# Pooling mixer, gated recurrence and product-key expert layer in one block

A Trainium2 kernel in Tile, and a series of changes to it. Each change is traced through the code, then its result is given.

The kernel runs one block over 512 tokens of width 1024: four groups of windowed pooling, a layer norm, a convolution and linear-recurrence mixer, then a product-key expert layer. Matmuls in the large projections use three products of high and low F32R parts, which `split` makes with a ScalarE copy and a subtract on VectorE or GpSimd. Weights stream through the three-slot `wraw` tag, PSUM results use eight slots of tag `bank`, and activations sit in pools that open and close as the phases change. Beside the four pooling groups, `ada` multiplies twelve 512-column pieces of `w_ada_2` by `cact`, and `ada_fin` sums them over partitions with a matmul and stores them to `ada_d`. Semaphores come from tracked reads and writes of each tile, and a slot is handed on when every access of its earlier tile is finished.

## The inputs

The reference program's inputs, by name, type and shape:

~~~text
x: float32 [1, 512, 1024]
ln_g: float32 [1, 1024]
ln_b: float32 [1, 1024]
pool_w_in: float32 [1, 1024, 4096]
pool_w_grp: float32 [1, 4, 512, 512]
pool_scale: float32 [1, 2048]
pool_w_out: float32 [1, 2048, 1024]
nsa_w_in: float32 [0, 1024, 3632]
nsa_cmp_pos_k: float32 [0, 32, 64]
nsa_cmp_w1_k: float32 [0, 2048, 256]
nsa_cmp_w2_k: float32 [0, 256, 64]
nsa_cmp_pos_v: float32 [0, 32, 64]
nsa_cmp_w1_v: float32 [0, 2048, 256]
nsa_cmp_w2_v: float32 [0, 256, 64]
nsa_w_out: float32 [0, 1024, 1024]
c_2: float32 [1, 1024]
w_ada_2: float32 [1, 1024, 6144]
b_ada_2: float32 [1, 6144]
norm1_g_2: float32 [1, 1024]
w_in_2: float32 [1, 1024, 2560]
conv_a_w_2: float32 [1, 3, 512]
conv_b_w_2: float32 [1, 4, 512]
conv_b_b_2: float32 [1, 512]
w_r_2: float32 [1, 8, 64, 64]
b_r_2: float32 [1, 8, 64]
w_i_2: float32 [1, 8, 64, 64]
b_i_2: float32 [1, 8, 64]
lru_lambda_2: float32 [1, 8, 64]
gn_a_2: float32 [1, 512]
gn_b_2: float32 [1, 512]
w_out_2: float32 [1, 1024, 1024]
norm2_g_2: float32 [1, 1024]
w_q_2: float32 [1, 1024, 1024]
sub_keys_2: float32 [1, 8, 2, 128, 64]
expert_u_2: float32 [1, 16384, 1024]
expert_v_2: float32 [1, 16384, 1024]
final_g_2: float32 [1024]
~~~

## The kernel

This version passes the check below.

~~~python
from contextlib import ExitStack
import numpy as np
import concourse.bass as bass
import concourse.tile as tile
from concourse import mybir
F32 = mybir.dt.float32
F32R = mybir.dt.float32r
BF = mybir.dt.bfloat16
I32 = mybir.dt.int32
U32 = mybir.dt.uint32
AF = mybir.ActivationFunctionType
OP = mybir.AluOpType
AX = mybir.AxisListType
PSUM = bass.MemoryType.PSUM
T, D, P = 512, 1024, 128
NT, KD = T // P, D // P
ALPHA = 2.0 ** 0.25
LN_EPS, EPS = 1e-5, 1e-6
WINDOWS = (2, 4, 8, 16)
NG = 1
RA = 21
GB = 1
def body(tc, a):
    nc = tc.nc
    with ExitStack() as outer:
        _body(tc, nc, a, outer)
def _body(tc, nc, a, outer):
    V, S, G, PE = nc.vector, nc.scalar, nc.gpsimd, nc.tensor
    pers = outer.enter_context(tc.tile_pool(name="pers", bufs=1))
    ps = outer.enter_context(tc.tile_pool(name="ps", bufs=8, space=PSUM))
    front = ExitStack()
    act = front.enter_context(tc.tile_pool(name="act", bufs=4, side="right"))
    wp = outer.enter_context(tc.tile_pool(name="wp", bufs=3))
    tiny = outer.enter_context(tc.tile_pool(name="tiny", bufs=2))
    def bank(name="bank"):
        return ps.tile([P, 512], F32, name=name, tag="bank")
    def split(hi, lo, src, pool=False):
        S.activation(hi, src, AF.Copy)
        if pool:
            G.tensor_tensor(lo, src, hi.bitcast(F32), op=OP.subtract)
        else:
            V.tensor_tensor(lo, src, hi.bitcast(F32), op=OP.subtract)
    nload = [0, 1 << 30]
    def wload(src, shape):
        raw = wp.tile([P, 1024], F32, name="wraw", tag="wraw", bufs=3)
        nc.sync.dma_start(raw.rearrange("p (a b) -> p a b", a=shape), src)
        hi = wp.tile([P, 1024], F32R, name="whi", tag="whi")
        lo = wp.tile([P, 1024], F32R, name="wlo", tag="wlo")
        nload[0] += 1
        split(hi, lo, raw, nload[0] % nload[1] == 0)
        r = lambda t: t.rearrange("p (a b) -> p a b", a=shape)
        return r(hi), r(lo)
    def wcols(w, c0, n):
        return wload(w[:, c0:c0 + n].rearrange("(k p) c -> p k c", p=P), KD)
    def mm3(out, l, r, first, last):
        PE.matmul(out, lhsT=l[0], rhs=r[0], start=first, stop=False)
        PE.matmul(out, lhsT=l[0], rhs=r[1], start=False, stop=False)
        PE.matmul(out, lhsT=l[1], rhs=r[0], start=False, stop=last)
    def r4(name, shape=(P, D), dt=F32):
        return pers.tile(list(shape), dt, name=name, tag="r4", bufs=4)
    ya = [r4(f"ya{t}") for t in range(NT)]
    xv = a["x"].rearrange("b (n p) d -> p (b n) d", p=P)
    for t in range(NT):
        nc.sync.dma_start(ya[t], xv[:, t, :])
    ident = pers.tile([P, P], F32, name="ident")
    ii = pers.tile([P, P], F32, name="ii")
    G.iota(ii, pattern=[[1, P]], base=0, channel_multiplier=-1, allow_small_or_imprecise_dtypes=True)
    V.tensor_scalar(ident, ii, 0.0, None, op0=OP.is_equal)
    ones = pers.tile([P, 1], F32, name="ones")
    V.memset(ones, 1.0)
    rcnt = pers.tile([P, 16], F32, name="rcnt")
    for i in range(16):
        V.memset(rcnt[:, i:i + 1], 1.0 / (i + 1))
    blk = pers.tile([P, P], F32, name="blk")
    V.memset(blk, 0.0)
    for s in range(2):
        V.memset(blk[s * 64:(s + 1) * 64, s * 64:(s + 1) * 64], 1.0 / 64)
    p1 = ExitStack()
    front2 = ExitStack()
    xp = p1.enter_context(tc.tile_pool(name="xp", bufs=1))
    sm = front2.enter_context(tc.tile_pool(name="sm", bufs=7, side="right"))
    sp_ = p1.enter_context(tc.tile_pool(name="sp_", bufs=3))
    adp = p1.enter_context(tc.tile_pool(name="adp", bufs=1))
    xT = xp.tile([P, KD, T], F32, name="xT")
    def act_tiles():
        return ([act.tile([P, 2, T], F32R, name="ah", tag="ah") for _ in range(4)],
                [act.tile([P, 2, T], F32R, name="al", tag="al") for _ in range(4)])
    def at(pair, k):
        return pair[0][k // 2][:, k % 2, :], pair[1][k // 2][:, k % 2, :]
    xh = xp.tile([P, 4, 2, T], F32R, name="xh")
    xl = xp.tile([P, 4, 2, T], F32R, name="xl")
    xhl = ([xh[:, i] for i in range(4)], [xl[:, i] for i in range(4)])
    for k in range(KD):
        b = bank()
        for t in range(NT):
            PE.transpose(b[:, t * P:(t + 1) * P], ya[t][:, k * P:(k + 1) * P], ident)
        h, l = at(xhl, k)
        S.activation(h, b, AF.Copy)
        V.tensor_tensor(l, b, h.bitcast(F32), op=OP.subtract)
        S.activation(xT[:, k, :], b, AF.Copy)
    col = {}
    vin = pers.tile([P, P], F32, name="vin")
    V.memset(vin, 0.0)
    row = 0
    for name in ("c_2", "pool_scale", "norm1_g_2", "conv_a_w_2", "conv_b_w_2", "conv_b_b_2",
                 "b_r_2", "b_i_2", "lru_lambda_2", "gn_a_2", "gn_b_2"):
        n = int(np.prod(a[name].shape)) // P
        src = bass.AP(tensor=a[name].tensor, offset=a[name].offset, ap=[[P, n], [1, P]])
        nc.sync.dma_start(vin[row:row + n, :], src)
        col[name] = (row, n)
        row += n
    cols = pers.tile([P, P], F32, name="cols")
    def cv(name, i=0, n=1):
        return cols[:, col[name][0] + i:col[name][0] + i + n]
    w_in = a["pool_w_in"][0]
    def z_group(g, other=()):
        r = []
        for c in range(4):
            next(iter(other), None)
            w = wcols(w_in, 2048 + (g * 4 + c) * P, P)
            b = bank()
            for k in range(KD):
                mm3(b, (w[0][:, k], w[1][:, k]), at(xhl, k), k == 0, k == KD - 1)
            r.append(sm.tile([P, T], F32, name="sz", tag="sz", bufs=5))
            S.activation(r[c], b, AF.Silu)
        return r
    def x_group(g, xg):
        w_ = WINDOWS[g]
        for q in range(4):
            src = xT[:, 2 * q:2 * q + 2, :]
            cur, step = src, 1
            while step < w_:
                nxt = sp_.tile([P, 2, T], F32, name="sw", tag="sw")
                V.tensor_tensor(nxt[:, :, step:], cur[:, :, step:], cur[:, :, :T - step], op=OP.add)
                S.activation(nxt[:, :, :step], cur[:, :, :step], AF.Copy)
                cur, step = nxt, 2 * step
            e = sp_.tile([P, 2, T], F32, name="xe", tag="sw")
            V.scalar_tensor_tensor(e, cur, 1.0 / w_, src, op0=OP.mult, op1=OP.subtract)
            n = w_ - 1
            V.tensor_tensor(e[:, :, :n], cur[:, :, :n], rcnt[:, None, :n].to_broadcast([P, 2, n]), op=OP.mult)
            V.tensor_tensor(e[:, :, :n], e[:, :, :n], src[:, :, :n], op=OP.subtract)
            split(xg[0][q], xg[1][q], e)
            yield
    def m_group(g, xg):
        r = []
        for c in range(4):
            w = wcols(w_in, g * 512 + c * P, P)
            b = bank()
            for k in range(KD):
                mm3(b, (w[0][:, k], w[1][:, k]), at(xg, k), k == 0, k == KD - 1)
            h = sm.tile([P, T], F32R, name="sh", tag="sh")
            l = sm.tile([P, T], F32R, name="sl", tag="sl")
            split(h, l, b)
            r.append((h, l))
        return r
    def gate_group(g, mhl, sz):
        r = []
        for half in range(2):
            w = wload(a["pool_w_grp"][0, g, :, half * 256:(half + 1) * 256].rearrange("(k p) c -> p k c", p=P), 4)
            for cc in range(2):
                d = half * 2 + cc
                b = bank()
                for k in range(4):
                    s = slice(cc * P, (cc + 1) * P)
                    mm3(b, (w[0][:, k, s], w[1][:, k, s]), mhl[k], k == 0, k == 3)
                f = sz[d]
                V.scalar_tensor_tensor(f, b, cv("pool_scale", g * 4 + d), f, op0=OP.mult, op1=OP.mult)
                h = sm.tile([P, T], F32R, name="sh", tag="sh")
                l = sm.tile([P, T], F32R, name="sl", tag="sl")
                split(h, l, f)
                r.append((h, l))
        return r
    def y_group(g, ghl):
        for n in range(2):
            ws = []
            for kk in range(2):
                r0 = g * 512 + kk * 256
                ws.append(wload(a["pool_w_out"][0, r0:r0 + 256, n * 512:(n + 1) * 512]
                                .rearrange("(k p) c -> p k c", p=P), 2))
            for t in range(NT):
                b = bank()
                for k in range(4):
                    w = ws[k // 2]
                    s = slice(t * P, (t + 1) * P)
                    mm3(b, (ghl[k][0][:, s], ghl[k][1][:, s]), (w[0][:, k % 2], w[1][:, k % 2]), k == 0, k == 3)
                o = ya[t][:, n * 512:(n + 1) * 512]
                if g == 0:
                    V.scalar_tensor_tensor(o, o, ALPHA, b, op0=OP.mult, op1=OP.add)
                else:
                    V.tensor_tensor(o, o, b, op=OP.add)
                if n:
                    yield t
    ada_d = tc.dram_tile([6 * D], F32, name="ada_d")
    def ada(j):
        acc = adp.tile([P, 512], F32, name="acc", tag="acc", bufs=4)
        for k in range(KD):
            raw = adp.tile([P, 512], F32, name="araw", tag="araw", bufs=2)
            nc.sync.dma_start(raw, a["w_ada_2"][0, k * P:(k + 1) * P, j * 512:(j + 1) * 512])
            if k == 0:
                V.tensor_scalar(acc, raw, cact[:, 0:1], None, op0=OP.mult)
            else:
                V.scalar_tensor_tensor(acc, raw, cact[:, k:k + 1], acc, op0=OP.mult, op1=OP.add)
        return acc
    def ada_fin(j, acc):
        r = adp.tile([P, 512], F32, name="araw", tag="araw", bufs=2)
        nc.sync.dma_start(r[0:1, :], a["b_ada_2"][:, j * 512:(j + 1) * 512])
        b = bank()
        PE.matmul(b[0:1, :], lhsT=ones, rhs=acc, start=True, stop=True)
        V.tensor_tensor(r[0:1, :], r[0:1, :], b[0:1, :], op=OP.add)
        nc.sync.dma_start(ada_d[j * 512:(j + 1) * 512].rearrange("(o d) -> o d", o=1), r[0:1, :])
    sz = z_group(0)
    b = bank()
    PE.transpose(b[:, :P], vin, ident)
    V.tensor_copy(cols, b[:, :P])
    cact = pers.tile([P, KD], F32, name="cact")
    S.activation(cact, cv("c_2", 0, KD), AF.Silu)
    xg = act_tiles()
    list(x_group(0, xg))
    nload[1] = 2
    accs = {}
    for g in range(4):
        mhl = m_group(g, xg)
        ghl = gate_group(g, mhl, sz)
        if g < 3:
            xg = act_tiles()
            sz = z_group(g + 1, x_group(g + 1, xg))
        for j in list(accs):
            ada_fin(j, accs.pop(j))
        if g < 3:
            for j in range(4 * g, 4 * g + 4):
                accs[j] = ada(j)
            for _ in y_group(g, ghl):
                pass
    p1.close()
    y_last = y_group(3, ghl)
    epst = pers.tile([P, 1], F32, name="epst")
    V.memset(epst, EPS)
    c15 = pers.tile([P, 1], F32, name="c15")
    V.memset(c15, 1.5)
    def rsqrt1(v, scale, eps):
        new = lambda nm: tiny.tile([P, 1], F32, name=nm, tag=nm)
        w, s, q, r = new("rw"), new("rs"), new("rq"), new("rr")
        V.tensor_scalar(w, v, scale, eps, op0=OP.mult, op1=OP.add)
        S.activation(s, w, AF.Sqrt)
        V.reciprocal(s, s)
        V.tensor_tensor(q, s, s, op=OP.mult)
        V.tensor_tensor(q, q, w, op=OP.mult)
        V.tensor_scalar(q, q, -0.5, 1.5, op0=OP.mult, op1=OP.add)
        V.tensor_tensor(r, s, q, op=OP.mult)
        return r
    def bcast_row(dst, src):
        nc.sync.dma_start(dst, bass.AP(tensor=src.tensor, offset=src.offset, ap=[[0, P], [1, D]]))
    def rms(t, xn):
        ss = tiny.tile([P, 1], F32, name="ss", tag="ss")
        S.activation(xn, ya[t], AF.Square, accum_out=ss)
        r = rsqrt1(ss, 1.0 / D, EPS)
        S.activation(xn, ya[t], AF.Identity, scale=r)
    def norm_T(pool, xn, t, which, put):
        for kk in range(2):
            b = bank()
            for k in range(4):
                kd = kk * 4 + k
                src = xn[:, kd * P:(kd + 1) * P]
                if which:
                    src = xn.rearrange("p (c k) -> p k c", k=KD)[:, kd]
                PE.transpose(b[:, k * P:(k + 1) * P], src, ident)
            f = pool.tile([P, 4, P], F32, name="nf", tag="nf")
            for k in range(4):
                kd = kk * 4 + k
                m, s = mod[:, which, kd:kd + 1], acol[:, 3 * which * KD + kd:3 * which * KD + kd + 1]
                if kk:
                    V.tensor_scalar(f[:, k, :], b[:, k * P:(k + 1) * P], m, s, op0=OP.mult, op1=OP.add)
                else:
                    S.activation(f[:, k, :], b[:, k * P:(k + 1) * P], AF.Identity, bias=s, scale=m)
            put(f, t, kk)
    p2b = ExitStack()
    yp = p2b.enter_context(tc.tile_pool(name="yp", bufs=1, reuse_waits="tile"))
    p2 = ExitStack()
    tp = p2.enter_context(tc.tile_pool(name="tp", bufs=2, reuse_waits="tile"))
    rp = p2.enter_context(tc.tile_pool(name="rp", bufs=1, reuse_waits="tile"))
    vin2 = rp.tile([P, P], F32, name="vin2")
    V.memset(vin2, 0.0)
    nc.sync.dma_start(vin2[:24, :], ada_d[:3 * D].rearrange("(r c) -> r c", c=P))
    n2 = rp.tile([P, KD], F32, name="n2")
    nc.sync.dma_start(n2, a["norm2_g_2"][0].rearrange("(p k) -> p k", k=KD))
    acol = pers.tile([P, 48], F32, name="acol")
    nc.sync.dma_start(acol[:, 24:40].rearrange("p (j k) -> p j k", j=2),
                      ada_d[3 * D:5 * D].rearrange("(j p k) -> p j k", j=2, k=KD))
    mod = pers.tile([P, 2, KD], F32, name="mod")
    lng = rp.tile([P, D], F32, name="lng")
    lnb = rp.tile([P, D], F32, name="lnb")
    g1r = yp.tile([P, D], F32, name="g1r")
    bcast_row(lng, a["ln_g"])
    bcast_row(lnb, a["ln_b"])
    bcast_row(g1r, ada_d[2 * D:3 * D])
    h1 = act_tiles()
    def put1(f, t, kk):
        for i in range(2):
            h, l = h1[0][2 * kk + i], h1[1][2 * kk + i]
            split(h[:, :, t * P:(t + 1) * P], l[:, :, t * P:(t + 1) * P], f[:, 2 * i:2 * i + 2, :])
    xns = {}
    def ln_tile(t):
        y = ya[t]
        st = tiny.tile([P, 2, 6], F32, name="st", tag="st")
        for n in range(2):
            V.bn_stats(st[:, n, :], y[:, n * 512:(n + 1) * 512])
        mv = tiny.tile([P, 2], F32, name="mv", tag="mv")
        V.bn_aggr(mv, st)
        r = rsqrt1(mv[:, 1:2], 1.0, LN_EPS)
        nb = tiny.tile([P, 1], F32, name="nb", tag="nb")
        V.scalar_tensor_tensor(nb, mv[:, 0:1], -1.0, r, op0=OP.mult, op1=OP.mult)
        S.activation(y, y, AF.Identity, bias=nb, scale=r)
        V.tensor_tensor(y, y, lng, op=OP.mult)
        V.tensor_tensor(y, y, lnb, op=OP.add)
        xns[t] = tp.tile([P, D], F32, name="xn", tag="xn")
        rms(t, xns[t])
    def mods():
        b = bank()
        PE.transpose(b[:, :P], vin2, ident)
        V.tensor_copy(acol[:, :24], b[:, :24])
        for i in range(2):
            V.tensor_scalar(mod[:, i], acol[:, (3 * i + 1) * KD:(3 * i + 2) * KD], 1.0, None, op0=OP.add)
            V.tensor_tensor(mod[:, i], mod[:, i], n2 if i else cv("norm1_g_2", 0, KD), op=OP.mult)
    for t in range(NT):
        next(y_last)
        if t == 2:
            mods()
        if t >= 2:
            norm_T(tp, xns[t - 2], t - 2, 0, put1)
        ln_tile(t)
    front2.close()
    cp = p2.enter_context(tc.tile_pool(name="cp", bufs=16, reuse_waits="tile"))
    lam = cv("lru_lambda_2", 0, 4)
    q4 = lambda n: tiny.tile([P, 4], F32, name=n, bufs=1)
    e4, s4, s2_, p4, m4 = q4("e4"), q4("s4"), q4("s24"), q4("p4"), q4("m4")
    V.scalar_tensor_tensor(m4, lam, -1.0, lam, op0=OP.mult, op1=OP.min)
    S.activation(e4, m4, AF.Exp)
    V.tensor_scalar(p4, e4, 2.0, None, op0=OP.add)
    V.reciprocal(p4, p4)
    V.tensor_tensor(s4, e4, p4, op=OP.mult)
    V.tensor_tensor(s2_, s4, s4, op=OP.mult)
    V.memset(p4, 1.0 / 19)
    for d in (17, 15, 13, 11, 9, 7, 5, 3, 1):
        V.tensor_tensor(p4, p4, s2_, op=OP.mult)
        V.tensor_scalar(p4, p4, 1.0 / d, None, op0=OP.add)
    V.tensor_tensor(p4, p4, s4, op=OP.mult)
    V.tensor_scalar(m4, lam, -1.0, 0.0, op0=OP.mult, op1=OP.max)
    V.scalar_tensor_tensor(p4, p4, 2.0, m4, op0=OP.mult, op1=OP.add)
    sp4 = q4("sp4")
    V.tensor_scalar(sp4, p4, 4.0, None, op0=OP.mult)
    wri = rp.tile([P, 2, 4, P], F32, name="wri")
    G.memset(wri, 0.0)
    for i, name in enumerate(("w_r_2", "w_i_2")):
        for s in range(2):
            nc.sync.dma_start(wri[s * 64:(s + 1) * 64, i, :, s * 64:(s + 1) * 64],
                              a[name][0].rearrange("(c s) i j -> s i c j", s=2)[s])
    def f(name):
        return cp.tile([P, T], F32, name=name, tag="f")
    H = T // 2
    def zstart(sec, c):
        return wcols(a["w_in_2"][0], sec * 512 + c * P, P), bank()
    def zhalf(z, h):
        w, b = z
        for k in range(KD):
            o = slice(h * H, (h + 1) * H)
            x = at(h1, k)
            mm3(b[:, o], (w[0][:, k], w[1][:, k]), (x[0][:, o], x[1][:, o]), k == 0, k == KD - 1)
    def zchunk(sec, c):
        w, b = zstart(sec, c)
        for k in range(KD):
            mm3(b, (w[0][:, k], w[1][:, k]), at(h1, k), k == 0, k == KD - 1)
        return b
    def conv(dst, src, name, K, c, first=None):
        w = lambda k: cv(name, k * 4 + c)
        if first is None:
            V.tensor_scalar(dst, src, w(K - 1), None, op0=OP.mult)
        else:
            V.tensor_scalar(dst, src, w(K - 1), first, op0=OP.mult, op1=OP.add)
        for j in range(1, K):
            V.scalar_tensor_tensor(dst[:, j:], src[:, :T - j], w(K - 1 - j), dst[:, j:], op0=OP.mult, op1=OP.add)
    def headnorm(y, dst, gname, c):
        sq = f("sq")
        S.activation(sq, y, AF.Square)
        def fin():
            b = bank()
            PE.matmul(b, lhsT=blk, rhs=sq, start=True, stop=True)
            r, q = f("hr"), f("hq")
            S.activation(r, b, AF.Ln, bias=epst)
            S.activation(r, r, AF.Exp, scale=-0.5)
            S.activation(q, r, AF.Square)
            V.scalar_tensor_tensor(q, b, EPS, q, op0=OP.add, op1=OP.mult)
            V.tensor_scalar(q, q, -0.5, 1.5, op0=OP.mult, op1=OP.add)
            V.tensor_tensor(r, r, q, op=OP.mult)
            V.scalar_tensor_tensor(y, y, cv(gname, c), r, op0=OP.mult, op1=OP.mult)
            split(dst[0], dst[1], y)
        return fin
    yT = [[yp.tile([P, T], F32R, name=f"yh{i}") for i in range(8)],
          [yp.tile([P, T], F32R, name=f"yl{i}") for i in range(8)]]
    def gates(c, zr, xr):
        br, bi = bank(), bank()
        PE.matmul(br, lhsT=wri[:, 0, c], rhs=xr, start=True, stop=True)
        PE.matmul(bi, lhsT=wri[:, 1, c], rhs=xr, start=True, stop=True)
        return br, bi
    def lru(c, br, bi, xr, ge):
        r, i_ = f("r"), f("i")
        S.activation(r, br, AF.Sigmoid, bias=cv("b_r_2", c))
        S.activation(i_, bi, AF.Sigmoid, bias=cv("b_i_2", c))
        S.activation(r, r, AF.Tanh, scale=sp4[:, c:c + 1])
        s_, w_, q = f("s_"), f("w_"), f("q")
        V.tensor_scalar(w_, r, 1e-30, None, op0=OP.max)
        S.activation(s_, w_, AF.Ln)
        S.activation(s_, s_, AF.Exp, scale=-0.5)
        S.activation(q, s_, AF.Square)
        V.tensor_tensor(q, q, w_, op=OP.mult)
        S.activation(q, q, AF.Identity, bias=c15, scale=-0.5)
        V.tensor_tensor(s_, s_, r, op=OP.mult)
        V.tensor_tensor(s_, s_, q, op=OP.mult)
        S.activation(w_, r, AF.Identity, bias=1.0)
        V.reciprocal(w_, w_)
        V.scalar_tensor_tensor(s_, s_, 2.0, w_, op0=OP.mult, op1=OP.mult)
        S.activation(r, r, AF.Identity, bias=1.0, scale=-1.0)
        V.tensor_tensor(r, r, w_, op=OP.mult)
        V.tensor_tensor(i_, i_, xr, op=OP.mult)
        V.tensor_tensor(s_, s_, i_, op=OP.mult)
        V.tensor_tensor_scan(i_, r, s_, 0.0, op0=OP.mult, op1=OP.add)
        V.tensor_tensor(i_, i_, ge, op=OP.mult)
        return headnorm(i_, (yT[0][4 + c], yT[1][4 + c]), "gn_b_2", c)
    zr_, xr_, ge_ = {}, {}, {}
    def have_r(c, b):
        zr = f("zr")
        xr_[c] = f("xr")
        S.activation(zr, b, AF.Copy)
        conv(xr_[c], zr, "conv_b_w_2", 4, c, cv("conv_b_b_2", c))
    def have_g(c, b):
        ge_[c] = f("ge")
        S.activation(ge_[c], b, AF.Gelu_apprx_tanh)
    nload[1] = 2
    zs = [zstart(*o) for o in ((3, 0), (4, 0), (3, 1))]
    zhalf(zs[0], 0)
    norm_T(tp, xns[2], 2, 0, put1)
    zhalf(zs[1], 0)
    norm_T(tp, xns[3], 3, 0, put1)
    zhalf(zs[2], 0)
    for z in zs:
        zhalf(z, 1)
    have_r(0, zs[0][1])
    have_g(0, zs[1][1])
    have_r(1, zs[2][1])
    gg = gates(0, None, xr_[0])
    have_g(1, zchunk(4, 1))
    fins = [lru(0, *gg, xr_[0], ge_[0])]
    for c in range(4):
        gc, cx = f("gc"), f("cx")
        S.activation(gc, zchunk(1, c), AF.Copy)
        if c < 3:
            gg = gates(c + 1, None, xr_[c + 1])
        b = zchunk(2, c)
        V.tensor_tensor(gc, gc, b, op=OP.mult)
        conv(cx, gc, "conv_a_w_2", 3, c)
        b = zchunk(0, c)
        V.tensor_tensor(cx, cx, b, op=OP.mult)
        fins.append(headnorm(cx, (yT[0][c], yT[1][c]), "gn_a_2", c))
        fins.pop(0)()
        if c < 2:
            have_r(c + 2, zchunk(3, c + 2))
        if c < 3:
            lf = lru(c + 1, *gg, xr_[c + 1], ge_[c + 1])
        if c < 2:
            have_g(c + 2, zchunk(4, c + 2))
        if c < 3:
            fins.pop(0)()
            fins.append(lf)
    korder = (0, 1, 2, 4, 5, 6, 7, 3)
    def wout(n, kk):
        return wload(a["w_out_2"][0, kk * 512:(kk + 1) * 512, n * 256:(n + 1) * 256]
                     .rearrange("(k p) c -> p k c", p=P), 4)
    def omm(b, ws, t, k):
        w = ws[k // 4]
        s = slice(t * P, (t + 1) * P)
        mm3(b, (yT[0][k][:, s], yT[1][k][:, s]), (w[0][:, k % 4], w[1][:, k % 4]), k == korder[0], k == korder[-1])
    def oadd(b, t, n, w=256):
        tmp = op_.tile([P, w], F32, name="ot", tag=f"ot{w}")
        o = slice(n * w, (n + 1) * w)
        V.tensor_tensor(tmp, b, g1r[:, o], op=OP.mult)
        G.tensor_tensor(ya[t][:, o], ya[t][:, o], tmp, op=OP.add)
    bs = [bank() for _ in range(NT)]
    ws = [wout(0, 0), wout(0, 1)]
    for k in korder[:6]:
        for t in range(NT):
            omm(bs[t][:, :256], ws, t, k)
    fins.pop(0)()
    for k in korder[6:]:
        for t in range(NT):
            omm(bs[t][:, :256], ws, t, k)
    p2.close()
    front.close()
    hp = outer.enter_context(tc.tile_pool(name="hp", bufs=1, side="right", reuse_waits="tile"))
    selp = outer.enter_context(tc.tile_pool(name="selp", bufs=NT, side="right", reuse_waits="tile"))
    p2c = ExitStack()
    tp = p2c.enter_context(tc.tile_pool(name="tp3", bufs=2, side="right", reuse_waits="tile"))
    op_ = p2c.enter_context(tc.tile_pool(name="op_", bufs=3, side="right", reuse_waits="tile"))
    ws = {kk: wout(1, kk) for kk in (1, 0)}
    for t in range(NT):
        for k in korder:
            omm(bs[t][:, 256:], ws, t, k)
        oadd(bs[t], t, 0, 512)
    h2 = [hp.tile([P, KD, T], F32R, name=n) for n in ("h2h", "h2l")]
    h2k = lambda k: (h2[0][:, k, :], h2[1][:, k, :])
    hrow = {}
    def rowload(src):
        r = tp.tile([P, D], F32, name="rowp", tag="rowp", bufs=1)
        bcast_row(r, src)
        return r
    def put2(f, t, kk):
        split(h2[0][:, kk * 4:kk * 4 + 4, t * P:(t + 1) * P], h2[1][:, kk * 4:kk * 4 + 4, t * P:(t + 1) * P], f)
    def norm2(t):
        xns[t] = tp.tile([P, D], F32, name="xn", tag="xn")
        rms(t, xns[t])
        if t < NG:
            hrow[t] = hp.tile([P, D], F32, name=f"hrow{t}")
            G.tensor_tensor(hrow[t], xns[t], rowload(a["norm2_g_2"]), op=OP.mult)
            r = rowload(ada_d[4 * D:5 * D])
            G.tensor_scalar(r, r, 1.0, None, op0=OP.add)
            G.tensor_tensor(hrow[t], hrow[t], r, op=OP.mult)
            G.tensor_tensor(hrow[t], hrow[t], rowload(ada_d[3 * D:4 * D]), op=OP.add)
    bs = [bank() for _ in range(NT)]
    torder = list(range(NG, NT)) + list(range(NG))
    x2_d = tc.dram_tile([NT, P, D], F32, name="x2_d")
    ws = [wout(2, kk) for kk in range(2)]
    for t in torder:
        for k in korder:
            omm(bs[t][:, :256], ws, t, k)
    ws = [wout(3, kk) for kk in range(2)]
    for i, t in enumerate(torder):
        for k in korder:
            omm(bs[t][:, 256:], ws, t, k)
        oadd(bs[t], t, 1, 512)
        nc.sync.dma_start(x2_d[t], ya[t])
        norm2(t)
        if i >= 2:
            norm_T(tp, xns[torder[i - 2]], torder[i - 2], 1, put2)
    p2b.close()
    dn = outer.enter_context(tc.tile_pool(name="dn", bufs=2, reuse_waits="tile"))
    p3 = ExitStack()
    kp = p3.enter_context(tc.tile_pool(name="kp", bufs=1, reuse_waits="tile"))
    kn = wp.tile([P, 8, 2, 64], F32, name="kn", tag="wraw", bufs=3)
    nc.sync.dma_start(kn, a["sub_keys_2"][0].rearrange("h c n d -> n h c d"))
    kT = kp.tile([P, 8, 256], F32, name="kT")
    G.memset(kT, 0.0)
    def keys():
        for hh in range(2):
            b = bank()
            for h in range(4):
                PE.transpose(b[:, h * P:(h + 1) * P], kn[:, hh * 4 + h].rearrange("n c d -> n (c d)"), ident)
            for s in range(2):
                S.activation(kT[s * 64:(s + 1) * 64, hh * 4:hh * 4 + 4, s * P:(s + 1) * P],
                             b[s * 64:(s + 1) * 64, :].rearrange("p (h n) -> p h n", h=4), AF.Copy)
    NEG = -3.4e38
    def wq(h):
        return wload(a["w_q_2"][0, :, h * P:(h + 1) * P].rearrange("(p k) c -> p k c", k=KD), KD)
    def qpart(w, b, ts):
        o = slice(ts[0] * P, (ts[-1] + 1) * P)
        for k in range(KD):
            x = h2k(k)
            mm3(b[:, o], (w[0][:, k], w[1][:, k]), (x[0][:, o], x[1][:, o]), k == 0, k == KD - 1)
    def scores(h, qb):
        qT = kp.tile([P, T], F32, name="qT", tag="qT", bufs=2)
        S.activation(qT, qb, AF.Copy)
        sc_ = r4("sc", (P, 8, P))
        for tt in range(2):
            b = bank()
            for t in range(2):
                PE.matmul(b[:, t * 256:(t + 1) * 256], lhsT=qT[:, (tt * 2 + t) * P:(tt * 2 + t + 1) * P],
                          rhs=kT[:, h], start=True, stop=True)
            sc = sc_[:, tt * 4:tt * 4 + 4, :]
            S.activation(sc, b.rearrange("p (c n) -> p c n", n=P), AF.Copy)
            for j in range(4):
                t = tt * 2 + j // 2
                if t >= NG:
                    top16(t, 2 * h + j % 2, sc[:, j, :])
        for t in range(NG):
            nc.sync.dma_start(sc_d[t, :, 2 * h:2 * h + 2, :], sc_[:, 2 * t:2 * t + 2, :])
    def top16(t, hc, src):
        tmp = kp2.tile([P, P], F32, name="tmpk", tag="tmpk", bufs=2)
        m0, m1 = top[t][:, hc, 0:8], top[t][:, hc, 8:16]
        V.max(out=m0, in_=src)
        V.match_replace(out=tmp, in_to_replace=m0, in_values=src, imm_value=NEG)
        V.max(out=m1, in_=tmp)
        V.max_index(out=ti[t][:, hc, 0:8], in_max=m0, in_values=src)
        V.max_index(out=ti[t][:, hc, 8:16], in_max=m1, in_values=tmp)
    sc_d = tc.dram_tile([NG, P, 16, P], F32, name="sc_d")
    ND = T - NG * P
    U, W = a["expert_u_2"][0], a["expert_v_2"][0]
    hd = lambda k: tuple(x[:, k, NG * P:] for x in h2)
    gl = {}
    def stage_a(i):
        uh = dn.tile([P, KD, P], F32R, name="uh", tag="uh")
        ul = dn.tile([P, KD, P], F32R, name="ul", tag="ul")
        ut = dn.tile([P, KD, P], F32, name="ut", tag="ut", bufs=1)
        if i < RA:
            raw = wp.tile([P, D], F32, name="uraw", tag="wraw", bufs=3)
            nc.sync.dma_start(raw, U[i * P:(i + 1) * P, :])
            for kk in range(2):
                b = bank()
                for k in range(4):
                    PE.transpose(b[:, k * P:(k + 1) * P], raw.rearrange("e (c k) -> e k c", k=KD)[:, kk * 4 + k], ident)
                fl = lambda x: x[:, kk * 4:kk * 4 + 4].rearrange("p k e -> p (k e)")
                S.activation(fl(uh), b, AF.Copy)
                S.activation(fl(ut), b, AF.Copy)
                G.tensor_tensor(fl(ul), fl(ut), fl(uh).bitcast(F32), op=OP.subtract)
        else:
            raw = wp.tile([P, 4, 256], F32, name="uraw", tag="wraw", bufs=3)
            for q in range(4):
                nc.sync.dma_start(raw[32 * q:32 * q + 32],
                                  U[i * P:(i + 1) * P, q * 256:(q + 1) * 256].rearrange("(a r) d -> r a d", a=4))
            V.transpose(out=ut.rearrange("p k (a r) -> p a k r", a=4), in_=raw.rearrange("p a (c k) -> p a k c", k=KD))
            split(uh, ul, ut)
        b = bank()
        for k in range(KD):
            mm3(b[:, :ND], (uh[:, k], ul[:, k]), hd(k), k == 0, k == KD - 1)
        gl[i] = dn.tile([P, ND], F32, name="gl", tag="gl", bufs=RA + 2)
        S.activation(gl[i], b[:, :ND], AF.Gelu)
    TB = 32
    NB = ND // TB
    g_d = tc.dram_tile([NB, P, P, TB], F32, name="g_d")
    outp = {}
    def stage_v(i):
        if i == 0:
            for t in range(ND // P):
                for n in range(2):
                    outp[t, n] = bank(f"o{t}{n}")
        if i % 4 == 0:
            stage_v.G = gsp.tile([P, NB, 4, TB], F32, name="gt", tag="gt", bufs=2)
            nc.sync.dma_start(stage_v.G.rearrange("j b i t -> j b (i t)"),
                              g_d[:, :, i:i + 4, :].rearrange("b j i t -> j b (i t)"))
        w = gl.pop(i)
        V.tensor_tensor(w.rearrange("p (b t) -> p b t", t=TB), w.rearrange("p (b t) -> p b t", t=TB),
                        stage_v.G[:, :, i % 4, :], op=OP.mult)
        wh = dn.tile([P, ND], F32R, name="wh", tag="wh")
        wl = dn.tile([P, ND], F32R, name="wl", tag="wl")
        split(wh, wl, w)
        vh, vl = wload(W[i * P:(i + 1) * P, :].rearrange("p (o d) -> p o d", o=1), 1)
        for t in range(ND // P):
            s = slice(t * P, (t + 1) * P)
            for n in range(2):
                o = slice(n * 512, (n + 1) * 512)
                mm3(outp[t, n], (wh[:, s], wl[:, s]), (vh[:, 0, o], vl[:, 0, o]), i == 0, i == P - 1)
    na = 0
    def run_a(n):
        nonlocal na
        for _ in range(n):
            if na < RA:
                stage_a(na)
                na += 1
    nload[1] = 1
    wqs = [wq(h) for h in range(2)]
    qbs = [bank() for h in range(2)]
    qpart(wqs[0], qbs[0], (1, 2))
    norm_T(tp, xns[torder[2]], torder[2], 1, put2)
    qpart(wqs[1], qbs[1], (1, 2))
    norm_T(tp, xns[torder[3]], torder[3], 1, put2)
    keys()
    for h in range(2):
        qpart(wqs[h], qbs[h], (3,))
        qpart(wqs[h], qbs[h], (0,))
    p2c.close()
    p3b = ExitStack()
    kp2 = p3b.enter_context(tc.tile_pool(name="kp2", bufs=1, side="right", reuse_waits="tile"))
    top = [kp2.tile([P, 16, 16], F32, name=f"top{t}") for t in range(NT)]
    ti = [kp2.tile([P, 16, 16], U32, name=f"ti{t}") for t in range(NT)]
    last = None
    for h in range(8):
        if h >= 2:
            w = wq(h)
            b = bank()
            qpart(w, b, (0, 1, 2, 3))
        else:
            b = qbs[h]
        if last:
            scores(*last)
        if h % 2:
            run_a(1)
        last = (h, b)
    offs = []
    for k in range(16):
        offs.append(sum(16 // (j + 1) for j in range(k)))
    offt = pers.tile([P, 16], BF, name="offt")
    doff = pers.tile([P, 16], BF, name="doff")
    io16 = pers.tile([P, 16], BF, name="io16")
    for k in range(16):
        G.memset(offt[:, k:k + 1], float(offs[k]))
        G.memset(doff[:, k:k + 1], float(offs[k] - (offs[k - 1] if k else 0)))
        G.memset(io16[:, k:k + 1], float(k))
    def topk(t):
        if t < NG:
            for hh in range(2):
                sc = r4("sc", (P, 8, P))
                nc.sync.dma_start(sc, sc_d[t, :, hh * 8:hh * 8 + 8, :])
                for j in range(8):
                    top16(t, hh * 8 + j, sc[:, j, :])
        cand = kp2.tile([P, 8, 50], F32, name="cand")
        tv = top[t].rearrange("p (h c) k -> p h c k", c=2)
        for k in range(8):
            nb = 16 // (k + 1)
            V.tensor_tensor(cand[:, :, offs[k]:offs[k] + nb], tv[:, :, 0, k:k + 1].to_broadcast([P, 8, nb]),
                            tv[:, :, 1, :nb], op=OP.add)
        V.tensor_tensor(cand[:, :, 42:50], tv[:, :, 0, 8:16], tv[:, :, 1, 0:1].to_broadcast([P, 8, 8]), op=OP.add)
        best = kp2.tile([P, 8, 16], F32, name="best")
        pos = kp2.tile([P, 8, 16], U32, name="pos")
        for h in range(8):
            tmp = kp2.tile([P, P], F32, name="tmpk", tag="tmpk", bufs=2)
            c2 = tmp[:, :50]
            src = cand[:, h, :]
            V.max(out=best[:, h, 0:8], in_=src)
            V.match_replace(out=c2, in_to_replace=best[:, h, 0:8], in_values=src, imm_value=NEG)
            V.max(out=best[:, h, 8:16], in_=c2)
            V.max_index(out=pos[:, h, 0:8], in_max=best[:, h, 0:8], in_values=src)
            V.max_index(out=pos[:, h, 8:16], in_max=best[:, h, 8:16], in_values=c2)
        dt = kp2.tile([P, 16, 16], BF, name="dt")
        V.tensor_copy(dt[:, :, 0:1], ti[t][:, :, 0:1])
        V.tensor_tensor(dt[:, :, 1:], ti[t][:, :, 1:], ti[t][:, :, :15], op=OP.subtract)
        dv = dt.rearrange("p (h c) k -> p h c k", c=2)
        pb = kp2.tile([P, 8, 16], BF, name="pb")
        V.tensor_copy(pb, pos)
        cmp_ = r4("cmp_", (P, 8, 16, 16), BF)
        prod = r4("prod", (P, 8, 16, 16), BF)
        full = [P, 8, 16, 16]
        row = lambda r: r[:, None, None, :].to_broadcast(full)
        key = lambda c: dv[:, :, c, :][:, :, None, :].to_broadcast(full)
        res = {}
        def pick(x, edges, vals, name):
            if edges is not None:
                V.tensor_tensor(cmp_, x[:, :, :, None].to_broadcast(full), row(edges), op=OP.is_ge)
            G.tensor_tensor(prod, cmp_, vals, op=OP.mult)
            r = (kp2 if name == "oa" else selp).tile([P, 8, 16], F32, name=name, tag=name)
            V.tensor_reduce(r, prod, axis=AX.X, op=OP.add)
            return r
        i1 = pick(pb, offt, key(0), "i1")
        oa = pick(pb, None, row(doff), "oa")
        V.tensor_tensor(pb, pb, oa, op=OP.subtract)
        i2 = pick(pb, io16, key(1), "i2")
        g = selp.tile([P, 8, 16], F32, name="g", tag="g")
        V.tensor_tensor(g, best, best[:, :, 0:1].to_broadcast([P, 8, 16]), op=OP.subtract)
        S.activation(g, g, AF.Exp)
        den = kp2.tile([P, 8], F32, name="den")
        V.tensor_reduce(den, g, axis=AX.X, op=OP.add)
        V.reciprocal(den, den)
        V.tensor_tensor(g, g, den[:, :, None].to_broadcast([P, 8, 16]), op=OP.mult)
        fl = lambda x: x.rearrange("p h k -> p (h k)")
        return fl(i1), fl(i2), fl(g)
    scores(*last)
    nload[1] = 1 << 30
    p3.close()
    p4 = ExitStack()
    stg = p4.enter_context(tc.tile_pool(name="stg", bufs=2, reuse_waits="tile"))
    iorow = pers.tile([P, P], F32, name="iorow")
    G.iota(iorow, pattern=[[1, P]], base=0, channel_multiplier=0, allow_small_or_imprecise_dtypes=True)
    def onehot2(sT, t0):
        o2 = r4("o2", (P, 8, P))
        j, k = iorow[:, None, :].to_broadcast([P, 8, P]), sT[:, 1, t0:t0 + 8][:, :, None].to_broadcast([P, 8, P])
        if t0 // 8 % 4 == 1:
            V.tensor_tensor(o2, j, k, op=OP.is_equal)
        else:
            G.tensor_tensor(o2, j, k, op=OP.subtract)
            S.activation(o2, o2, AF.Abs)
            S.activation(o2, o2, AF.Relu, bias=1.0, scale=-1.0)
        return o2
    def g_tile(t):
        b = bank()
        for j in range(3):
            PE.transpose(b[:, j * P:(j + 1) * P], sel[t][j], ident)
        sT = stg.tile([P, 3, P], F32, name="sT", tag="sT")
        S.activation(sT, b[:, :3 * P].rearrange("p (j t) -> p j t", j=3), AF.Copy)
        o2s = {0: onehot2(sT, 0)}
        for tq in range(P // 4):
            tok = tq * 4
            if tok % 8 == 0 and tok + 8 < P:
                o2s[tok + 8] = onehot2(sT, tok + 8)
            if tok % TB == 0:
                gs = stg.tile([P, P, TB], F32, name="gs", tag="gs", bufs=GB)
            o2 = o2s[tok // 8 * 8]
            b = bank()
            for u in range(4):
                og = stg.tile([P, P], F32, name="og", tag="og", bufs=6)
                V.tensor_scalar(og, iorow, sT[:, 0, tok + u:tok + u + 1], sT[:, 2, tok + u:tok + u + 1],
                                op0=OP.is_equal, op1=OP.mult)
                PE.matmul(b[:, u * P:(u + 1) * P], lhsT=o2[:, tok % 8 + u], rhs=og, start=True, stop=True)
            S.activation(gs[:, :, tok % TB:tok % TB + 4].rearrange("j i t -> j t i"),
                         b.rearrange("j (t i) -> j t i", t=4), AF.Copy)
            if tok % TB == TB - 4:
                nc.sync.dma_start(g_d[(t - NG) * (P // TB) + tok // TB], gs)
            if tq % 10 == 9:
                run_a(1)
    sel = {}
    dense_t = list(range(NG, NT))
    run_a(2)
    sel[dense_t[0]] = topk(dense_t[0])
    for n, t in enumerate(dense_t):
        run_a(2)
        if n + 1 < len(dense_t):
            sel[dense_t[n + 1]] = topk(dense_t[n + 1])
        g_tile(t)
    for t in range(NG):
        sel[t] = topk(t)
    run_a(RA)
    p4.close()
    p3b.close()
    gsp = outer.enter_context(tc.tile_pool(name="gsp", bufs=2, reuse_waits="tile"))
    gp = outer.enter_context(tc.tile_pool(name="gp", bufs=3, reuse_waits="tile"))
    idx, cf, acc = {}, {}, {}
    BT = 16
    for t in range(NG):
        f_ = gp.tile([P, P], F32, name="idf", tag="idf")
        V.scalar_tensor_tensor(f_, sel[t][0], float(P), sel[t][1], op0=OP.mult, op1=OP.add)
        idx[t] = gp.tile([P, P], I32, name=f"idx{t}", bufs=1)
        V.tensor_copy(idx[t], f_)
        cf[t] = gp.tile([P, P], F32, name=f"cf{t}", bufs=1)
        acc[t] = gp.tile([P, D], F32, name=f"acc{t}", bufs=1)
    def gat(t, s, src, name):
        r = r4(name)
        G.indirect_dma_start(out=r, out_offset=None, in_=src,
                             in_offset=bass.IndirectOffsetOnAxis(ap=idx[t][:, s:s + 1], axis=0))
        return r
    def gather_u(t, s):
        r = gat(t, s, U, "gu")
        junk = gp.tile([P, D], BF, name="junk", tag="junk", bufs=1)
        V.scalar_tensor_tensor(junk, r, 1.0, hrow[t], op0=OP.mult, op1=OP.mult, accum_out=cf[t][:, s:s + 1])
        if s % BT == BT - 1:
            o = slice(s + 1 - BT, s + 1)
            S.activation(cf[t][:, o], cf[t][:, o], AF.Gelu)
            V.tensor_tensor(cf[t][:, o], cf[t][:, o], sel[t][2][:, o], op=OP.mult)
    def gather_v(t, s):
        r = gat(t, s, W, "gv")
        if s == 0:
            V.tensor_scalar(acc[t], r, cf[t][:, 0:1], None, op0=OP.mult)
        else:
            V.scalar_tensor_tensor(acc[t], r, cf[t][:, s:s + 1], acc[t], op0=OP.mult, op1=OP.add)
    todo = []
    for t in range(NG):
        for bt in range(P // BT + 1):
            for s in range(BT):
                if bt < P // BT:
                    todo.append((gather_u, t, bt * BT + s))
                if bt:
                    todo.append((gather_v, t, (bt - 1) * BT + s))
    done = 0
    for i in range(P):
        if i + RA < P:
            stage_a(i + RA)
        stage_v(i)
        upto = min(len(todo), int(len(todo) * (i + 1) / 118))
        for f_, t, s in todo[done:upto]:
            f_(t, s)
        done = max(done, upto)
    g2r = gp.tile([P, D], F32, name="g2r", bufs=1)
    fgr = gp.tile([P, D], F32, name="fgr", bufs=1)
    bcast_row(g2r, ada_d[5 * D:6 * D])
    bcast_row(fgr, a["final_g_2"])
    ov = a["out"].rearrange("b (n p) d -> p (b n) d", p=P)
    xs = {}
    for t in range(NT):
        xs[t] = r4("x2")
        nc.sync.dma_start(xs[t], x2_d[t])
    for t in range(NT):
        tmp = wp.tile([P, D], F32, name="ft", tag="wraw", bufs=3)
        for n in range(2):
            o = slice(n * 512, (n + 1) * 512)
            V.tensor_tensor(tmp[:, o], acc[t][:, o] if t < NG else outp[t - NG, n], g2r[:, o], op=OP.mult)
        V.tensor_tensor(xs[t], xs[t], tmp, op=OP.add)
        ss = tiny.tile([P, 1], F32, name="ss", tag="ss")
        S.activation(tmp, xs[t], AF.Square, accum_out=ss)
        r = rsqrt1(ss, 1.0 / D, EPS)
        V.scalar_tensor_tensor(tmp, xs[t], r, fgr, op0=OP.mult, op1=OP.mult)
        nc.sync.dma_start(ov[:, t, :], tmp)
_INS = ['x', 'ln_g', 'ln_b', 'pool_w_in', 'pool_w_grp', 'pool_scale', 'pool_w_out', 'c_2', 'w_ada_2', 'b_ada_2',
        'norm1_g_2', 'w_in_2', 'conv_a_w_2', 'conv_b_w_2', 'conv_b_b_2', 'w_r_2', 'b_r_2', 'w_i_2', 'b_i_2',
        'lru_lambda_2', 'gn_a_2', 'gn_b_2', 'w_out_2', 'norm2_g_2', 'w_q_2', 'sub_keys_2', 'expert_u_2',
        'expert_v_2', 'final_g_2']
def kernel(**inputs):
    import concourse.bacc as bacc
    from concourse.bass_utils import run_bass_kernel_spmd
    nc = bacc.Bacc("TRN2", target_bir_lowering=False, num_devices=1)
    arrays, aps = {}, {}
    for name in _INS:
        v = np.ascontiguousarray(inputs[name])
        arrays[f"in_{name}"] = v
        aps[name] = nc.dram_tensor(f"in_{name}", v.shape, mybir.dt.from_np(v.dtype), kind="ExternalInput").ap()
    aps["out"] = nc.dram_tensor("out", (1, T, D), F32, kind="ExternalOutput").ap()
    with tile.TileContext(nc, schedule_with_timeline_sim=True) as tc:
        body(tc, aps)
    r = run_bass_kernel_spmd(nc, [arrays], core_ids=[0])
    return r.results[0]["out"]
~~~

## The check

Each version is built for the chip and then run in the instruction-level simulator with its race detector on. The run must end, and the outputs must be finite and agree with the reference within bounds. A version can fail by a data race (a PSUM bank conflict among them), a semaphore race, a deadlock, NaN or inf, wrong values, a read of memory that it has not written, or a refusal by the build. The simulator fills memory that was never written with NaN and refuses most reads of bytes that still belong to an earlier tile. Tile gives a tile its slot at its first write; tiles of one tag take their slots in the order in which the code first writes them, while other ready work may be reordered; a deadlock over slots is found when the kernel is built.

## Change 1, to the kernel above

~~~diff
--- before.py
+++ after.py
@@ -197,9 +197,10 @@
             raw = adp.tile([P, 512], F32, name="araw", tag="araw", bufs=2)
             nc.sync.dma_start(raw, a["w_ada_2"][0, k * P:(k + 1) * P, j * 512:(j + 1) * 512])
             if k == 0:
-                V.tensor_scalar(acc, raw, cact[:, 0:1], None, op0=OP.mult)
+                S.activation(acc, raw, AF.Identity, scale=cact[:, 0:1])
             else:
-                V.scalar_tensor_tensor(acc, raw, cact[:, k:k + 1], acc, op0=OP.mult, op1=OP.add)
+                S.activation(raw, raw, AF.Identity, scale=cact[:, k:k + 1])
+                G.tensor_tensor(acc, acc, raw, op=OP.add)
         return acc
     def ada_fin(j, acc):
         r = adp.tile([P, 512], F32, name="araw", tag="araw", bufs=2)
@@ -216,21 +217,19 @@
     S.activation(cact, cv("c_2", 0, KD), AF.Silu)
     xg = act_tiles()
     list(x_group(0, xg))
-    nload[1] = 2
-    accs = {}
+    nload[1] = 3
     for g in range(4):
+        if g < 3:
+            accs = [ada(4 * g + j) for j in range(4)]
         mhl = m_group(g, xg)
         ghl = gate_group(g, mhl, sz)
         if g < 3:
             xg = act_tiles()
             sz = z_group(g + 1, x_group(g + 1, xg))
-        for j in list(accs):
-            ada_fin(j, accs.pop(j))
-        if g < 3:
-            for j in range(4 * g, 4 * g + 4):
-                accs[j] = ada(j)
             for _ in y_group(g, ghl):
                 pass
+            for j in range(4):
+                ada_fin(4 * g + j, accs[j])
     p1.close()
     y_last = y_group(3, ghl)
     epst = pers.tile([P, 1], F32, name="epst")
~~~

In `ada`, the change moves the products to ScalarE and the running sum to GpSimd, starts each group's `ada` before `m_group`, runs `ada_fin` after the same group's `y_group`, and sets `nload[1]` to 3. Two things are to be checked: whether each group's `ada_fin` releases the four `acc` slots before the next group's `ada` first writes them, and whether every `araw` slot is refilled only after its last reader.

`acc` has `bufs=4`, and `[ada(4 * g + j) for j in range(4)]` first writes four tiles per trip. Their only reader outside `ada` is `PE.matmul(b[0:1, :], lhsT=ones, rhs=acc, start=True, stop=True)`, which `ada_fin(4 * g + j, accs[j])` issues four times at the end of the same trip. `m_group`, `gate_group`, `z_group` and `y_group` take no `acc` slot between. Trip g + 1 therefore waits for matmuls that stand earlier in the code, and 12 tiles pass through 4 slots without a circle.

`araw` has 2 slots and 36 tiles per trip: 32 loads and the four `r` of `ada_fin`. For `k == 0` the reader is ScalarE's product into `acc`. For the other seven blocks ScalarE scales `raw` in place, and `G.tensor_tensor(acc, acc, raw, op=OP.add)` reads it. An `r` ends with its store to `ada_d`. A slot's release depends on every accessor, so the DMA that next takes the slot waits for the GpSimd add as well as the scaling. With `nload[1] = 3`, GpSimd's share of the weight splits reads `raw` in SBUF.

Verdict: it passes the check.

Result: the version passed the check.

## Change 2, on top of change 1

~~~diff
--- before.py
+++ after.py
@@ -197,10 +197,9 @@
             raw = adp.tile([P, 512], F32, name="araw", tag="araw", bufs=2)
             nc.sync.dma_start(raw, a["w_ada_2"][0, k * P:(k + 1) * P, j * 512:(j + 1) * 512])
             if k == 0:
-                S.activation(acc, raw, AF.Identity, scale=cact[:, 0:1])
+                V.tensor_scalar(acc, raw, cact[:, 0:1], None, op0=OP.mult)
             else:
-                S.activation(raw, raw, AF.Identity, scale=cact[:, k:k + 1])
-                G.tensor_tensor(acc, acc, raw, op=OP.add)
+                V.scalar_tensor_tensor(acc, raw, cact[:, k:k + 1], acc, op0=OP.mult, op1=OP.add)
         return acc
     def ada_fin(j, acc):
         r = adp.tile([P, 512], F32, name="araw", tag="araw", bufs=2)
~~~

In `ada`, the change returns the scaling by `cact` and the accumulation into `acc` to VectorE, with one instruction per `araw` load, and keeps the order of the `ada` and `ada_fin` calls. Two things are to be checked: whether each `araw` slot is reloaded only after the VectorE instruction that reads it, and whether the four `acc` slots are free when the next group's `ada` first writes them.

`araw` has `bufs=2`, and each `ada` call loads `KD` = 8 tiles. Each tile has one reader: `V.tensor_scalar` at `k == 0`, and `V.scalar_tensor_tensor(acc, raw, cact[:, k:k + 1], acc, op0=OP.mult, op1=OP.add)` for k = 1 to 7. The load two tiles later takes the same slot, and its DMA waits for that VectorE instruction. The reader's other inputs are `cact`, written before the loop, and `acc` from the previous step, so it never needs a later load. The four `r` tiles share the tag and end with their stores to `ada_d`.

`acc` has four slots, filled by j = 0 to 3 at the head of a trip. The last reader of each is the matmul in `ada_fin(4 * g + j, accs[j])`, which the same trip issues after `y_group(g, ghl)`. Tile j of the next trip therefore waits for a matmul already issued, which needs only `ones`, its finished `acc` and one of eight banks. No later `acc` write is among those needs, so all twelve pieces of `ada_d` are produced.

Verdict: it passes the check.

Result: the version passed the check.

## Change 3, on top of change 2

~~~diff
--- before.py
+++ after.py
@@ -197,9 +197,9 @@
             raw = adp.tile([P, 512], F32, name="araw", tag="araw", bufs=2)
             nc.sync.dma_start(raw, a["w_ada_2"][0, k * P:(k + 1) * P, j * 512:(j + 1) * 512])
             if k == 0:
-                V.tensor_scalar(acc, raw, cact[:, 0:1], None, op0=OP.mult)
+                G.tensor_scalar(acc, raw, cact[:, 0:1], None, op0=OP.mult)
             else:
-                V.scalar_tensor_tensor(acc, raw, cact[:, k:k + 1], acc, op0=OP.mult, op1=OP.add)
+                G.scalar_tensor_tensor(acc, raw, cact[:, k:k + 1], acc, op0=OP.mult, op1=OP.add)
         return acc
     def ada_fin(j, acc):
         r = adp.tile([P, 512], F32, name="araw", tag="araw", bufs=2)
~~~

In `ada`, the change moves the first product and the later multiply-adds into `acc` from VectorE to GpSimd, with the same operands and the per-partition scalars from `cact`. Two things are to be checked: whether the build accepts `tensor_scalar` and `scalar_tensor_tensor` on GpSimd in these forms, and whether `acc` holds all `KD` terms before the matmul in `ada_fin` reads it.

`G.tensor_scalar(acc, raw, cact[:, 0:1], None, op0=OP.mult)` is one tensor with one scalar operation, and `norm2` also issues a `G.tensor_scalar`. `G.scalar_tensor_tensor(acc, raw, cact[:, k:k + 1], acc, op0=OP.mult, op1=OP.add)` is a different instruction, which joins a scalar multiply to the addition of a second tensor. It exists on VectorE only, and placing `raw`, `acc` and `cact` in SBUF does not give it a GpSimd form. At g = 0 the list calls `ada(0)`; k = 0 issues the product, and k = 1 enters the `else` branch and binds the multiply-add to GpSimd. The build meets there the first of 7 such instructions in this call, 84 over twelve calls, and refuses it.

Each multiply-add both reads and writes `acc`, so the code puts the eight steps in sequence. `ada_fin` comes after `y_group`, and its matmul reads `acc` after the eighth step. That order is sound, but it covers instructions the engine does not accept, so no program is produced.

Verdict: the build refuses it.

Result: the version was refused by the build.

~~~text
ValueError: I-388: Engine Pool is invalid for TensorScalarPtr instruction. Must be DVE. A scalar_tensor_tensor runs only on the Vector engine (DVE), and the compiler refuses the program. Use nc.vector.scalar_tensor_tensor
  line 888, in kernel: body(tc, aps)
  line 26, in body: _body(tc, nc, a, outer)
  line 222, in _body: accs = [ada(4 * g + j) for j in range(4)]
  line 202, in ada: G.scalar_tensor_tensor(acc, raw, cact[:, k:k + 1], acc, op0=OP.mult, op1=OP.add)
~~~

## Change 4, to the kernel above

~~~diff
--- before.py
+++ after.py
@@ -197,9 +197,10 @@
             raw = adp.tile([P, 512], F32, name="araw", tag="araw", bufs=2)
             nc.sync.dma_start(raw, a["w_ada_2"][0, k * P:(k + 1) * P, j * 512:(j + 1) * 512])
             if k == 0:
-                V.tensor_scalar(acc, raw, cact[:, 0:1], None, op0=OP.mult)
+                S.activation(acc, raw, AF.Identity, scale=cact[:, 0:1])
             else:
-                V.scalar_tensor_tensor(acc, raw, cact[:, k:k + 1], acc, op0=OP.mult, op1=OP.add)
+                S.activation(raw, raw, AF.Identity, scale=cact[:, k:k + 1])
+                G.tensor_tensor(acc, acc, raw, op=OP.add)
         return acc
     def ada_fin(j, acc):
         r = adp.tile([P, 512], F32, name="araw", tag="araw", bufs=2)
~~~

In `ada`, the change has ScalarE multiply by `cact`, into `acc` for the first block and in place in `raw` for the others, and has GpSimd add `raw` to `acc`. Two things are to be checked: whether the GpSimd add reads each `raw` after its scaling and before its `araw` slot is reloaded, and whether `ada_fin` releases the `acc` slots before the next group's `ada` writes them.

`araw` has two slots, and for k = 1 to 7 `S.activation(raw, raw, AF.Identity, scale=cact[:, k:k + 1])` rewrites the tile that the DMA filled. `G.tensor_tensor(acc, acc, raw, op=OP.add)` reads that result, a tracked read after write, so the add waits for the scaling. The load that next takes the slot needs its release, which depends on the scaling and the add. The add's other input is `acc` from step k - 1, earlier in the code. Both operands lie in the SBUF pool `adp`, and the Trainium skill's page "PSUM — Partial Sum Buffer" bars GpSimd from PSUM.

`accs` is empty at g = 0, so pieces 0 to 3 fill the four `acc` slots. At g = 1, `ada_fin(j, accs.pop(j))` issues their four matmuls before `accs[j] = ada(j)` first writes pieces 4 to 7. Trip 2 does the same for 8 to 11, and trip 3 finishes those four and starts none before `p1.close()`. Every slot's last reader precedes its next writer, so the waits end.

Verdict: it passes the check.

Result: the version passed the check.
